# A change to a kernel

A Trainium2 kernel in raw Bass. Each change is traced through the code before it is run; then its result is given, and at the end why.

## The inputs

From the reference program:

~~~python
D_MODEL = 1024
BATCH = 1
SEQ = 256
DEPTH = 2
N_MIXERS = 2
N_POOL_LAYERS = (DEPTH + 1) // 2
N_MLA_LAYERS = DEPTH // 2
POOL_WINDOWS = (2, 4, 8, 16)
N_POOL_GROUPS = len(POOL_WINDOWS)
POOL_GROUP = D_MODEL // N_POOL_GROUPS
N_HEADS = D_MODEL // 128
QK_NOPE_DIM = 128
QK_ROPE_DIM = 64
V_HEAD_DIM = 128
Q_LORA_RANK = 3 * D_MODEL // 8
KV_LORA_RANK = D_MODEL // 8
QK_HEAD_DIM = QK_NOPE_DIM + QK_ROPE_DIM
ROPE_THETA = 10000.0
Q_BLOCK = 128
D_FF = ((8 * D_MODEL // 3 + 255) // 256) * 256
RMS_EPS = 1e-6
DEPTH_2 = 1
MEM_LEN = 256
NSA_HEADS = 8
NSA_KV_HEADS = 2
NSA_HEAD_DIM = 64
NSA_REP = NSA_HEADS // NSA_KV_HEADS
CMP_BLOCK = 32
CMP_STRIDE = 16
SEL_BLOCK = 64
N_SELECT = 16
WINDOW = 512
NSA_WIDTH = NSA_HEADS * NSA_HEAD_DIM
KV_WIDTH = NSA_KV_HEADS * NSA_HEAD_DIM
GMLP_WIDTH = 256
GMLP_GROUPS = 4
GMLP_CHUNK = 128
CONV_WIDTH = 256
CONV_TAPS = 31
MIX_WIDTH = NSA_WIDTH + GMLP_WIDTH + CONV_WIDTH
IN_WIDTH = sum(IN_SPLITS)
XATTN_HEADS = 4
D_FF_2 = 2816
def setup_inputs(seed=0):
    out = dict(first_inputs(seed))
    for name, value in second_inputs(seed + 1).items():
        if name != "x":
            out[name + "_2"] = value
    return out
def setup_inputs(seed=0):
    import zlib
    import numpy as np
    out = dict(_drawn_inputs(seed))
    spreads = {}
    factors = {'norm_mix': 2.823,
     'norm_ffn': 2.699,
     'pool_scale': 2.942,
     'mla_q_norm': 8.0,
     'mla_kv_norm': 8.0,
     'mix_norm_g_2': 3.068,
     'gmlp_ln_g_2': 8.0,
     'gmlp_ln_b_2': 8.0,
     'gmlp_bs_2': 8.0,
     'conv_dw_b_2': 3.306,
     'conv_ln_g_2': 5.937,
     'conv_ln_b_2': 7.751,
     'mix_out_g_2': 3.68,
     'xattn_norm_g_2': 8.0,
     'mem_norm_g_2': 8.0,
     'ffn_norm_g_2': 4.936,
     'ffn_dw_b_2': 5.005,
     'final_norm_g_2': 2.894}
    for name, (base, spread) in spreads.items():
        noise = np.random.default_rng([zlib.crc32(name.encode()), seed]).standard_normal(out[name].shape)
        drawn = base * np.exp(spread * noise) if base else spread * noise
        out[name] = __import__('jax').numpy.asarray(drawn.astype(out[name].dtype))
    for name, factor in factors.items():
        out[name] = (out[name] * factor).astype(out[name].dtype)
    return out
~~~

## The kernel

This version passes the check below. Parts that the changes do not touch are left out, as marked.

~~~python
from contextlib import ExitStack
import numpy as np
import concourse.bass as bass
from concourse import mybir
F32 = mybir.dt.float32
F32R = mybir.dt.float32r
I32 = mybir.dt.int32
ACT = mybir.ActivationFunctionType
ALU = mybir.AluOpType
AX = mybir.AxisListType
P = 128
SEQ = 256
NT = SEQ // P
D = 1024
KD = D // P
# ... lines 16 to 26 left out
ROPE = 64
# ... lines 28 to 35 left out
NSA_HEADS = 8
DH = 64
GROUPS = 2
REP = NSA_HEADS // GROUPS
NSA_SCALE = float(DH) ** -0.5
CMP_BLOCK = 32
CMP_STRIDE = 16
NCMP = (SEQ - CMP_BLOCK) // CMP_STRIDE + 1
CMP_KT = CMP_BLOCK * DH // P
GW = 256
GG = 4
CW_ = 256
TAPS = 31
PAD = TAPS - 1
XHEADS = 4
QUERY_BANK = (5, 1, 0, 1)
XHD = D // XHEADS
XSCALE = float(XHD) ** -0.5
# ... lines 54 to 62 stand in the diff
C_QN, C_KVN = 32, 35
C_MIXN, C_MOUT, C_XN, C_MEMN, C_FN2 = 36, 44, 52, 60, 68
C_CDB = 76
C_CDW = 78
C_PE = C_CDW + 2 * TAPS
# ... lines 68 to 72 left out
K_ID = 0
K_MASK = K_ID + P
# ... lines 75 to 82 stand in the diff
    c[:, K_ID:K_ID + P] = np.eye(P, dtype=np.float32)
    causal = np.where(np.arange(P)[None, :] <= np.arange(P)[:, None], 0.0, NEG).astype(np.float32)
# ... lines 85 to 87 left out
    end = np.arange(NCMP) * CMP_STRIDE + CMP_BLOCK - 1
    ok = (end[None, None, :] <= t[:, :, None]).transpose(1, 0, 2).reshape(P, NT * NCMP)
    c[:, K_CB:K_CB + NT * NCMP] = np.where(ok, 0.0, NEG)
    c[:, K_C01:K_C01 + NT * NCMP] = ok
# ... lines 92 to 99 stand in the diff
        for tok in range(SEQ):
            lo = max(0, tok - win + 1)
# ... lines 102 to 173 left out
def build(nc, w, consts, bands, out):
    blocks = weight_blocks(w)
    names = [b[0] for b in blocks]
    at = {name: names.index(name) for name in names}
# ... lines 178 to 188 left out
    with ExitStack() as ctx:
        def sb(name, shape, dt=F32):
            return ctx.enter_context(nc.sbuf_tensor(name, shape, dt))
        def sem(name):
            return ctx.enter_context(nc.semaphore(name))
# ... lines 194 to 199 left out
        mh = sb("mh", [P, KD, SEQ], F32R)
        ml = sb("ml", [P, KD, SEQ], F32R)
# ... lines 202 to 207 left out
        con = sb("con", [P, NCONST])
# ... lines 209 to 224 left out
        def at_(name, shape, dt=F32, off=None):
            if off is not None:
                cursor[0] = off
            n = 4
            for d in shape[1:]:
                n *= d
            t = nc.alloc_sbuf_tensor_at(name, shape, dt, offset=base + cursor[0])
            cursor[0] += (n + 31) // 32 * 32
            assert cursor[0] <= REGION - 32, (name, cursor[0])
            return t
# ... lines 235 to 257 left out
        XN = 9 * D * 4
# ... lines 259 to 273 left out
        qt = at_("qt", [P, REP, SEQ], off=0)
        kvc = at_("kvc", [P, 2, SEQ])
        vsw = at_("vsw", [P, NT, 2 * P])
        x4 = at_("x4", [P, 2, GROUPS, SEQ])
        fl = at_("fl", [P, 2, CMP_KT, GROUPS, NCMP])
        cw1 = at_("cw1", [P, 2, CMP_KT, DH])
# ... lines 280 to 286 stand in the diff
        gate = at_("gate", [P, NT, 24])
        glf = at_("glf", [24, SEQ])
        acc2 = at_("acc2", [P, HALF])
        yn = at_("yn", [P, NT, D], off=XN)
        e1 = at_("e1", [P, HALF])
# ... lines 292 to 298 stand in the diff
        lst = at_("lst", [P, 64])
        x4_flat = x4[:, :, :, :].rearrange("p a g s -> p (a g s)")
        vg, uu = [x4_flat[:, i * HALF:(i + 1) * HALF].rearrange("p (t c) -> p t c", t=NT) for i in range(2)]
        pct = kvc[:, 0, :]
        ws = acc2[:, :]
        cm = [cw1[:, 0, :, :].rearrange("p k d -> p (k d)")[:, 240 * i:240 * i + 240] for i in range(4)]
# ... lines 305 to 308 left out
        bank = [ctx.enter_context(nc.psum_tensor(f"bank{i}", [P, HALF], F32)) for i in range(8)]
# ... lines 310 to 342 left out
        z_out, ksw_zero = sem("z_out"), sem("ksw_zero")
        z_params = sem("z_params")
        z_ws, ws_loaded, ws_cut = sem("z_ws"), sem("ws_loaded"), sem("ws_cut")
# ... lines 346 to 352 stand in the diff
                                                        sem("vn_done"), sem("mix_mm"), sem("gy_done"))
        ycs_t, cvln_done, cv_a, cy_done = sem("ycs_t"), sem("cvln_done"), sem("cv_a"), sem("cy_done")
        sc_mm, cm_e, pc_done, pc_t, pc_out = (sem("sc_mm"), sem("cm_e"), sem("pc_done"), sem("pc_t"),
                                             sem("pc_out"))
        mask_cut, acc_out, y_nsa = sem("mask_cut"), sem("acc_out"), sem("y_nsa")
        o_cmp, comp_in = sem("o_cmp"), sem("comp_in")
        n_mm, n_max, n_exp, n_t, n_out = sem("n_mm"), sem("n_max"), sem("n_exp"), sem("n_t"), sem("n_out")
        o_all, y_sq, y_rs, y_scaled = sem("o_all"), sem("y_sq"), sem("y_rs"), sem("y_scaled")
# ... lines 361 to 378 left out
        def _(sp):
            def load(n):
                _, _, parts = blocks[n]
                if n >= 3:
                    sp.wait_ge(hi_done, n - 2)
                    sp.wait_ge(lo_done, n - 2)
                for v, (ks, cs_), src in parts:
                    sp.dma_start(v(raw[n % 3])[:, ks, cs_], src).then_inc(raw_full[n % 3], 32 // len(parts))
            def ffn(layer):
# ... lines 388 to 390 left out
                def load_gu(s, j, n):
                    slot = raw[s][:, :].rearrange("p (k h c) -> p k h c", k=KD, h=2)
                    sp.wait_ge(hi_done, n - 2)
# ... lines 394 to 397 left out
                def load_d(s, j, m):
                    if not isinstance(m, int) or m >= 3:
                        sp.wait_ge(d_lo, m - 2)
                    sp.dma_start(draw[s][:, :], dn[bass.ds(j * P, P), :]).then_inc(d_full[s], 16)
                for j in range(3):
                    load_gu((n0 + j) % 3, j, n0 + j)
                sp.wait_ge(region_free, layer + 1)
# ... lines 405 to 413 left out
            for t in range(NT):
                sp.dma_start(xt[:, t, :], x_dram[:, t, :]).then_inc(x_loaded, 16)
# ... lines 416 to 431 left out
            def load_rows(part, signal):
                for i, r, src in part:
                    sp.dma_start(prow[i][r:r + src.shape[0], :], src).then_inc(signal, 16)
            load_rows(rows[:EARLY_ROWS], rows_loaded)
            sp.dma_start(memt[:, :, :], mem_dram).then_inc(mem_loaded, 16)
            load_rows(rows[EARLY_ROWS:], late_rows_loaded)
            n = 1
            while n < NB:
                if names[n].startswith("ffn"):
# ... lines 441 to 446 stand in the diff
                for c in range(2):
                    cs_ = slice(c * HALF, (c + 1) * HALF)
                    sp.wait_ge(scaled, NT + 2 * t + c + 1)
                    sp.dma_start(out_dram[:, t, cs_], xn[:, t, cs_]).then_inc(stored, 16)
            sp.wait_ge(stored, 16 * 2 * NT)
        @block.scalar
        def _(act):
            junk_writer = [None]
            def junk_for(signal, count, width):
                if junk_writer[0] is not None:
                    act.wait_ge(*junk_writer[0])
                junk_writer[0] = (signal, count)
                return junk[:, 0:width]
# ... lines 460 to 470 left out
            def squares(q, src, ready, first):
                for t in range(NT):
                    for c in range(2):
                        if ready is not None:
                            act.wait_ge(ready, first + 2 * t + c)
                        act.activation(junk_for(sq_done, 4 * q + 2 * t + c + 1, HALF),
                                       src[:, t, c * HALF:(c + 1) * HALF], ACT.Square, scale=ROOT_D,
                                       accum_out=ss[:, q, t, c:c + 1]).then_inc(sq_done, 1)
# ... lines 479 to 485 left out
            def mem_block(i):
                n = at[f"mem{i}"]
                act.wait_ge(block_used, n + 1)
                src = bank[7][:, :].rearrange("p (a s) -> p a s", a=2)
                if i < 4:
                    dst = km[:, 2 * i:2 * i + 2, :]
                else:
                    dst = vm[:, :, (i - 4) * 256:(i - 3) * 256]
                act.activation(dst, src, ACT.Copy).then_inc(mem_out, 1)
            def after(name):
                hi(at[name] + 3)
            def ffn(layer, before):
# ... lines 498 to 502 left out
                def step(j, i, jj):
# ... lines 504 to 510 left out
                    if layer == 2:
                        for half, dst in ((0, cg[s]), (1, cu[s])):
                            c2 = C_DW + 2 * NF2 + half * STEPS
                            cb = C_DW + 3 * NF2 + half * STEPS
                            act.activation(dst[:, :], b[:, half * SEQ:(half + 1) * SEQ], ACT.Identity,
                                           scale=col[:, bass.ds(j + c2, 1)],
# ... lines 517 to 551 left out
            act.dma_start(posi[:, :], w["positions"].rearrange("a (t p) -> p (a t)", p=P),
                          allow_slow_non_contiguous=True).then_inc(pos_loaded, 16)
# ... lines 554 to 588 left out
            for t in range(NT):
                act.activation(junk_for(mla_sq, t + 1, QLR), ds[:, t, 0:QLR], ACT.Square,
                               accum_out=mst[:, 0, 0, t:t + 1]).then_inc(mla_sq, 1)
# ... lines 592 to 596 left out
            for t in range(NT):
                act.activation(junk_for(mla_sq, t + 3, KVR), ds[:, t, QLR:QLR + KVR], ACT.Square,
                               accum_out=mst[:, 0, 1, t:t + 1]).then_inc(mla_sq, 1)
            after("down2")
            for f in range(4):
                act.wait_ge(cq_t, f // 2 + 1)
                act.activation(xh[:, f, :], bank[4 + f // 2][:, (f % 2) * SEQ:(f % 2 + 1) * SEQ], ACT.Copy,
                               scale=col[:, C_QN + f:C_QN + f + 1]).then_inc(cq_hi, 1)
# ... lines 605 to 676 left out
            act.activation(wst[:, :, :].rearrange("p g t -> p (g t)"), bank[0][:, :], ACT.Copy).then_inc(ws_out, 1)
            act.wait_ge(block_used, at["z_ksw"] + 1)
            act.wait_ge(ksw_zero, 1)
            for g in range(GROUPS):
                rows_ = slice(g * DH, (g + 1) * DH)
                ins = act.activation(ksw[rows_, g, :, :].rearrange("p a s -> p (a s)"), bank[6][rows_, :], ACT.Copy)
            ins.then_inc(z_out, 1)
            after("z_ksw")
            def nsa_exp(b, g):
                t, br, j0, n = BATCHES[b]
                keys = (t + 1) * P
                act.wait_ge(n_max, b + 1)
                if b >= 1:
                    act.wait_ge(n_t, 2 * (b - 1) + g + 1)
                for j in range(n):
                    h = g * REP + j0 + j
                    act.activation(s2[g][:, j * keys:(j + 1) * keys], bank[g][:, j * keys:(j + 1) * keys], ACT.Exp,
                                   scale=NSA_SCALE, bias=nst[:, 1, t, br, h:h + 1],
                                   accum_out=nst[:, 2, t, br, h:h + 1]).then_inc(n_exp, 1)
            def nsa_pt(b, g):
                act.wait_ge(n_t, 2 * b + g + 1)
                if b >= 1:
                    act.wait_ge(o_all, 2 * (b - 1) + g + 1)
                act.activation(p2[g], bank[6][:, :], ACT.Copy).then_inc(n_out, 1)
            def gelu_square(i):
                act.wait_ge(block_used, at[("z_v", "z_u")[i]] + 1)
                act.wait_ge(*((hc_done, 1) if i == 0 else (gz_d, 3)))
                act.activation(e1[:, :], bank[3][:, :], ACT.Square).then_inc(gz_a, 1)
            def gelu_tanh(i):
                act.wait_ge(gz_d, 3 * i + 2)
                act.activation(e1[:, :], e2[:, :], ACT.Tanh, scale=GELU_S).then_inc(gz_a, 1)
            nsa_exp(0, 0)
            act.wait_ge(block_used, at["z_vsw"] + 1)
            act.activation(vsw[:, :, :].rearrange("p a s -> p (a s)"), bank[7][:, :], ACT.Copy).then_inc(z_out, 1)
            after("z_vsw")
            nsa_exp(0, 1)
            act.wait_ge(block_used, at["z_gl"] + 1)
            act.activation(glf[:, :], bank[3][0:24, 0:SEQ], ACT.Tanh, scale=0.5).then_inc(gl_a, 1)
# ... lines 715 to 724 stand in the diff
            nsa_pt(0, 1)
            nsa_exp(1, 1)
            gelu_square(0)
            nsa_pt(1, 0)
# ... lines 729 to 733 left out
            act.wait_ge(cmp_mm, 1)
            hs = bank[2][0:DH, 0:60]
            act.activation(hg[:, 0, :], hs, ACT.Square).then_inc(cmp_a, 1)
            act.wait_ge(cmp_d, 2)
            act.activation(hg[:, 1, :], hg[:, 2, :], ACT.Tanh, scale=GELU_S).then_inc(cmp_a, 1)
            nsa_pt(2, 0)
            nsa_exp(3, 0)
            gelu_square(1)
            nsa_pt(2, 1)
            gelu_tanh(1)
# ... lines 744 to 792 stand in the diff
            split_t(7, xh, C_XN, 0)
            after(f"wout{WOUT_ORDER[3]}")
            def x_q(h):
                act.wait_ge(block_used, at[f"xq{h}"] + 1)
                act.activation(qx[:, 2 * h:2 * h + 2, :].rearrange("p a s -> p (a s)"), bank[QUERY_BANK[h]][:, :], ACT.Copy) \
# ... lines 798 to 835 left out
        def _(dve):
# ... lines 837 to 977 left out
            def after(name):
                lo(at[name] + 3)
# ... lines 980 to 1078 left out
            for i in range(2, 4):
                if i == 2:
                    dve.wait_ge(v_mm, 3)
                else:
                    dve.wait_ge(block_used, at["ukv"] + 1)
# ... lines 1084 to 1117 left out
            residual(2, block_used, at["wo3"] + 1)
            dve.sem_inc(region_free, 1)
            norm(4, 4, C_FFN + 8)
            after("wo3")
            ffn(1, "mem3")
# ... lines 1123 to 1130 stand in the diff
            split_t(5, xh, xl, C_MIXN, 0)
            after("mem5")
            times_rstd()
            after("z_a")
            dve.wait_ge(z_out, 1)
# ... lines 1136 to 1139 left out
            def conv(first, last):
                for k, c in VECTOR_TAPS[first:last]:
                    tap = col[:, C_CDW + 2 * k + c:C_CDW + 2 * k + c + 1]
                    if k == 0:
                        ins = dve.tensor_scalar(yc[:, 0, :], hc[:, 0, 0:SEQ], tap, col[:, C_CDB:C_CDB + 1],
                                                ALU.mult, ALU.add)
                    else:
                        if (k - 1, c) in VECTOR_TAPS:
                            dve.wait_ge(cv_tap, VECTOR_TAPS.index((k - 1, c)) + 1)
                        else:
                            dve.wait_ge(cv_tap_pool, k)
                        ins = dve.scalar_tensor_tensor(out=yc[:, c, :], in0=hc[:, c, k:k + SEQ], scalar=tap,
                                                       in1=yc[:, c, :], op0=ALU.mult, op1=ALU.add)
                    ins.then_inc(cv_tap, 1)
            def nsa_max(b):
                t, br, j0, n = BATCHES[b]
                dve.wait_ge(n_mm, b + 1)
                for g in range(GROUPS):
                    a = g * REP + j0
                    ins = dve.tensor_reduce(nst[:, 0, t, br, a:a + n], bank[g][:, :].rearrange("p (j s) -> p j s", j=n),
                                            AX.X, ALU.max)
                then(ins)
                top, bias = [nst[:, i, t, br, :].rearrange("p (g j) -> p g j", g=GROUPS)[:, :, j0:j0 + n] for i in (0, 1)]
                dve.tensor_scalar(bias, top, -NSA_SCALE, None, ALU.mult).then_inc(n_max, 1)
            def gelu_in(i):
                dve.wait_ge(gz_a, 2 * i + 1)
                dve.tensor_scalar(e3[:, :], e1[:, :], GELU_C, 1.0, ALU.mult, ALU.add).then_inc(gz_d, 1)
                dve.wait_ge(gz_d, 3 * i + 1)
                dve.tensor_tensor(e2[:, :], e3[:, :], bank[3][:, :], ALU.mult).then_inc(gz_d, 1)
            def gelu_out(i):
                dve.wait_ge(gz_a, 2 * i + 2)
                dve.scalar_tensor_tensor(out=(vg, uu)[i], in0=e1[:, :].rearrange("p (t c) -> p t c", t=NT), scalar=1.0,
                                         in1=bank[3][:, :].rearrange("p (t c) -> p t c", t=NT), op0=ALU.add,
                                         op1=ALU.mult).then_inc(gz_d, 1)
                dve.wait_ge(gz_d, 3 * i + 3)
            gv = gate[:, :, :].rearrange("p t (h b) -> p t b h", b=3)
            def acc_evict(t, br):
                dve.wait_ge(o_all, (2, 4, 8, 12)[2 * t + br])
                r = nst[:, 3, t, br, :]
                then(dve.reciprocal(r, nst[:, 2, t, br, :]))
                then(dve.tensor_tensor(r, r, gv[:, t, 1 + br, :], ALU.mult))
                r = r.rearrange("p (h d) -> p h d", d=1).to_broadcast([P, NSA_HEADS, DH])
                dst = (yn[:, t, 0:HALF], acc2[:, :])[br]
                dve.tensor_tensor(dst.rearrange("p (h d) -> p h d", d=DH),
                                  bank[4 + br][:, :].rearrange("p (h d) -> p h d", d=DH), r, ALU.mult) \
                   .then_inc(acc_out, 1)
                if br == 1:
                    dve.wait_ge(acc_out, 2 * t + 2)
                    return dve.tensor_tensor(yn[:, t, 0:HALF], yn[:, t, 0:HALF], acc2[:, :], ALU.add)
            def comp_add(t):
                dve.wait_ge(o_cmp, t + 1)
# ... lines 1191 to 1197 left out
            conv(12, 18)
            after("z_ksw")
            nsa_max(0)
            conv(18, 24)
# ... lines 1202 to 1212 stand in the diff
                              [list(x4[:, a, :, :].ap[0]), [2, CMP_KT], [SEQ, GROUPS], [CMP_STRIDE, NCMP]])
                pe_ = col[:, C_PE + a * CMP_KT:C_PE + (a + 1) * CMP_KT]
                pe_ = bass.AP(pe_.tensor, pe_.offset, [list(pe_.ap[0]), [1, CMP_KT], [0, GROUPS], [0, NCMP]])
# ... lines 1216 to 1222 stand in the diff
            for t in range(NT):
                dve.bn_stats(lst[:, 6 * t:6 * t + 6], vg[:, t, :])
            then(dve.memset(lst[:, 60:61], 0.0))
            for t in range(NT):
# ... lines 1227 to 1241 stand in the diff
            for t in range(NT):
                then(dve.tensor_scalar(vg[:, t, :], vg[:, t, :], lst[:, 12 + 2 * t:13 + 2 * t], lst[:, 20 + t:21 + t],
                                       ALU.subtract, ALU.mult))
            then(dve.tensor_tensor(vg, vg, lng[:, 0, 0:1, :].to_broadcast([P, NT, GW]), ALU.mult))
            dve.tensor_tensor(vg, vg, lng[:, 0, 1:2, :].to_broadcast([P, NT, GW]), ALU.add).then_inc(vn_done, 1)
            then(acc_evict(0, 1))
# ... lines 1248 to 1255 stand in the diff
                return ap.rearrange("p (t h n) -> p t h n", t=NT, h=NSA_HEADS)
            def m2(ap):
                return ap.rearrange("p (a n) -> p a n", n=NCMP)
            def over_heads(c0):
                return con[:, c0:c0 + NT * NCMP].rearrange("p (t a n) -> p t a n", t=NT, a=1) \
                    .to_broadcast([P, NT, NSA_HEADS, NCMP])
            def per_row(ap):
                return ap.rearrange("p (a b) -> p a b", b=1).to_broadcast([P, NT * NSA_HEADS, NCMP])
            mx = lst[:, 24:24 + 16]
# ... lines 1265 to 1279 stand in the diff
            then(dve.tensor_scalar(mx, mx, TINY, None, ALU.max))
            then(dve.reciprocal(mx, mx))
# ... lines 1282 to 1296 stand in the diff
            for t in range(NT):
                then(dve.tensor_scalar(e3[:, t * GW:(t + 1) * GW], bank[3][:, t * GW:(t + 1) * GW],
                                       lst[:, 40 + 2 * t:41 + 2 * t], lst[:, 44 + t:45 + t], ALU.subtract,
                                       ALU.mult))
            then(dve.tensor_tensor(e3v, e3v, lng[:, 1, 0:1, :].to_broadcast([P, NT, GW]), ALU.mult))
            dve.tensor_tensor(e2v, e3v, lng[:, 1, 1:2, :].to_broadcast([P, NT, GW]), ALU.add) \
               .then_inc(cvln_done, 1)
# ... lines 1304 to 1309 stand in the diff
            dve.sem_inc(y_nsa, 1)
            dve.wait_ge(y_rs, 1)
            for t in range(NT):
# ... lines 1313 to 1319 stand in the diff
            for t in range(NT):
                dve.wait_ge(y_rs, 2 + t)
# ... lines 1322 to 1327 stand in the diff
            normalise(7)
            split_t(7, xh, xl, C_XN, 0)
# ... lines 1330 to 1368 left out
        def _(pool):
# ... lines 1370 to 1409 left out
            inverse_rms(5)
            inverse_rms_after_norm()
# ... lines 1412 to 1418 stand in the diff
                .then_inc(ws_loaded, 16)
            pool.wait_ge(ws_loaded, 16)
            w3 = ws.rearrange("p (g s) -> p g s", g=GG)
            pool.affine_select(out=w3, in_=w3, compare_op=ALU.is_ge, fill=0.0, base=0,
                               pattern=[[0, GG], [-1, P]], channel_multiplier=1).then_inc(ws_cut, 1)
            def conv(k0, k1):
                for k in range(k0, k1):
                    tap = col[:, C_CDW + 2 * k + 1:C_CDW + 2 * k + 2]
                    if k == 0:
                        ins = pool.tensor_scalar(yc[:, 1, :], hc[:, 1, 0:SEQ], tap, col[:, C_CDB + 1:C_CDB + 2],
                                                 ALU.mult, ALU.add)
                    else:
                        pool.wait_ge(cv_tap_pool, k)
                        pool.tensor_scalar(tapped[:, :], hc[:, 1, k:k + SEQ], tap, None, ALU.mult) \
                            .then_inc(tapped_done, 1)
                        pool.wait_ge(tapped_done, k)
                        ins = pool.tensor_tensor(yc[:, 1, :], yc[:, 1, :], tapped[:, :], ALU.add)
                    ins.then_inc(cv_tap_pool, 1)
            def layer_norm_rstd(i, src, dst):
                pool.wait_ge(vn_done, 2 if i == 0 else 5)
# ... lines 1439 to 1447 left out
            pool.wait_ge(y_sq, 4)
            then(pool.tensor_scalar(lst[:, 56:60], lst[:, 34:38], 1.0 / 256, 4.0 * EPS, ALU.mult, ALU.add))
            pool.tensor_tensor(lst[:, 50:54], lst[:, 56:60], mhalf[:, 0:4], ALU.pow).then_inc(y_rs, 1)
            for t in range(NT):
                pool.wait_ge(y_sq, 5 + t)
# ... lines 1453 to 1463 left out
        def _(pe):
# ... lines 1465 to 1516 left out
            def mem_block(i, between=None):
                if i > 0:
                    pe.wait_ge(mem_out, i)
                if i < 4:
                    columns(f"mem{i}", 7, mh, ml, between)
                else:
                    tokens(f"mem{i}", 7, 2 * P, mh, ml)
# ... lines 1524 to 1539 left out
            def ffn(layer, e):
# ... lines 1541 to 1543 left out
                def first_up():
                    pe.wait_ge(lo_done, n0 + 1)
                    for of_lo in (False, True):
                        for k in range(KD):
                            pe.wait_ge(t_lo if of_lo else t_hi, KD * e + k + 1)
                            for half in range(2):
                                o = bank[4 + half][:, of_lo * SEQ:(of_lo + 1) * SEQ]
                                a = (2 * k + half) * P
                                for w_ in ((wh,) if of_lo else (wh, wl)):
                                    ins = pe.matmul(o, w_[n0 % 3][:, a:a + P], (xl if of_lo else xh)[:, k, :],
                                                    start=not of_lo and k == 0 and w_ is wh, stop=True,
                                                    skip_group_check=True)
# ... lines 1556 to 1577 left out
                def down_part(jj, t, c, first, last):
                    s = (m0 + jj) % 3
                    return three(bank[2 * t + c][:, :], hh[s][:, t * P:(t + 1) * P], hl[s][:, t * P:(t + 1) * P],
                                 dh[s][:, c * HALF:(c + 1) * HALF], dl[s][:, c * HALF:(c + 1) * HALF],
                                 first, last, skip_group_check=True)
# ... lines 1583 to 1628 left out
            for k in range(KD):
# ... lines 1630 to 1636 left out
                ins = pe.matmul(b[:, o + P:o + P + EDGE], xt[:, 0, ks], bandr[:, e0:e0 + EDGE], start=False, stop=True,
                                skip_group_check=True)
# ... lines 1639 to 1808 left out
            def tokens_half(name, b, t, a_hi, a_lo):
                h_, l_ = weights(name, KD, 2 * P)
                for k in range(KD):
                    ins = three(bank[b][:, t * 2 * P:(t + 1) * 2 * P], a_hi[:, k, t * P:(t + 1) * P],
                                a_lo[:, k, t * P:(t + 1) * P], h_[:, k, :], l_[:, k, :], k == 0, k == KD - 1)
                if t == 1:
                    ins.then_inc(block_used, 1)
# ... lines 1816 to 1835 left out
            def nsa_pv(b, g):
# ... lines 1837 to 1840 left out
                for j in range(n):
                    h = g * REP + j0 + j
                    for kt in range(t + 1):
                        i = j * (t + 1) + kt
                        c = br * P + g * DH
                        ins = pe.matmul(bank[4 + br][:, h * DH:(h + 1) * DH], p2[g][:, i * P:(i + 1) * P],
                                        vsw[:, kt, c:c + DH], start=(g, j0 + j, kt) == (0, 0, 0), stop=kt == t,
                                        skip_group_check=True)
# ... lines 1849 to 1883 left out
            pe.wait_ge(z_out, 6)
# ... lines 1885 to 1890 left out
            pe.wait_ge(z_ws, 48)
# ... lines 1892 to 1895 left out
            ins.then_inc(cmp_mm, 1)
            nsa_turn(1, 1)
            nsa_pv(1, 0)
            pe.wait_ge(gz_d, 3)
# ... lines 1900 to 1903 left out
            tokens_half("z_u", 3, 1, xh, xl)
# ... lines 1905 to 1950 stand in the diff
            for t in range(NT):
                pe.transpose(bank[2][0:120, t * P:(t + 1) * P], cm[3][:, t * 120:(t + 1) * 120], ident).then_inc(pc_t, 1)
# ... lines 1953 to 1972 stand in the diff
            pe.wait_ge(y_scaled, 6)
            turn(yn, 4, range(4))
# ... lines 1975 to 2062 left out
~~~

## The check

Each version is built for the chip and then run in the instruction-level simulator with its race detector on. The run must end, and the outputs must be finite and agree with the reference within bounds. A version can fail by a data race, a semaphore race, a deadlock, NaN or inf, wrong values, a read of memory that it has not written, or a refusal by the build. The simulator fills memory that was never written with NaN and refuses most reads of bytes that still belong to an earlier tile.

## Change 1, to the kernel above

~~~diff
--- before.py
+++ after.py
@@ -54,9 +54,8 @@
 GELU_C = 0.044715
 GELU_S = float(np.sqrt(2.0 / np.pi))
 WOUT_ORDER = (2, 3, 0, 1)
-POOL_TAPS = 25
-VECTOR_TAPS = ([(k, 0) for k in range(POOL_TAPS)]
-               + [(k, c) for k in range(POOL_TAPS, TAPS) for c in range(2)])
+POOL_TAPS = 18
+VECTOR_TAPS = [(k, 0) for k in range(TAPS)] + [(k, 1) for k in range(POOL_TAPS, TAPS)]
 BATCHES = ((0, 0, 0, 4), (0, 1, 0, 4), (1, 0, 0, 2), (1, 0, 2, 2), (1, 1, 0, 2), (1, 1, 2, 2))
 HEADS_DONE = [sum(GROUPS * x[3] for x in BATCHES[:b]) for b in range(len(BATCHES) + 1)]
 C_MIX0, C_MIX1, C_FFN = 0, 8, 16
@@ -75,8 +74,8 @@
 K_CB = K_MASK + 3 * P
 K_C01 = K_CB + NT * NCMP
 K_INV = K_C01 + NT * NCMP
-K_SEL = K_INV + ROPE // 2
-NCONST = K_SEL + GW
+K_BLK = K_INV + ROPE // 2
+NCONST = K_BLK + NSA_HEADS
 NPOOL = NG * P + NG * EDGE + NG * P
 def constants():
     c = np.zeros((P, NCONST), np.float32)
@@ -92,8 +91,8 @@
     theta = np.float32(10000.0)
     power = np.arange(0, ROPE, 2, dtype=np.float32) / np.float32(ROPE)
     c[:, K_INV:K_INV + ROPE // 2] = (np.float32(1.0) / (theta ** power).astype(np.float32))[None, :]
-    for g in range(GG):
-        c[g, K_SEL + g * GW // GG:K_SEL + (g + 1) * GW // GG] = 1.0
+    for h in range(NSA_HEADS):
+        c[h * NCMP:(h + 1) * NCMP, K_BLK + h] = 0.5
     bands = np.zeros((P, NPOOL), np.float32)
     full = np.zeros((NG, SEQ, SEQ), np.float64)
     for g, win in enumerate(POOL_WINDOWS):
@@ -280,7 +279,7 @@
         cw2 = at_("cw2", [DH, 2, DH])
         hg = at_("hg", [DH, 4, 2 * GROUPS * NCMP])
         kcm = at_("kcm", [P, GROUPS, NCMP])
-        vcs = at_("vcs", [NCMP, GROUPS, DH])
+        hvr = at_("hvr", [DH, NSA_HEADS * NCMP])
         vbd = at_("vbd", [P, NSA_HEADS * DH])
         hc = at_("hc", [P, 2, PAD + SEQ])
         yc = at_("yc", [P, 2, SEQ])
@@ -292,7 +291,7 @@
         e2 = at_("e2", [P, HALF])
         e3 = at_("e3", [P, HALF])
         wst = at_("wst", [P, GG, P])
-        bsr = at_("bsr", [GG, P])
+        bsc = at_("bsc", [P, GG])
         lng = at_("lng", [P, 2, 2, GW])
         p2 = [gain[:, g * HALF:(g + 1) * HALF] for g in range(GROUPS)]
         nst = at_("nst", [P, 4, NT, 2, NSA_HEADS])
@@ -346,7 +345,7 @@
         hc_done, cv_tap, cv_tap_pool = sem("hc_done"), sem("cv_tap"), sem("cv_tap_pool")
         shifted, fl_done, cmp_mm, cmp_a, cmp_d, cmp_out = (sem("shifted"), sem("fl_done"), sem("cmp_mm"),
                                                          sem("cmp_a"), sem("cmp_d"), sem("cmp_out"))
-        vbd_zero, vbd_set = sem("vbd_zero"), sem("vbd_set")
+        kcm_zero, vbd_set = sem("kcm_zero"), sem("vbd_set")
         gl_a, gl_t, gl_done = sem("gl_a"), sem("gl_t"), sem("gl_done")
         gz_a, gz_d = sem("gz_a"), sem("gz_d")
         ws_t, ws_out, ln_rs, vn_done, mix_mm, gy_done = (sem("ws_t"), sem("ws_out"), sem("ln_rs"),
@@ -441,6 +440,12 @@
                     ffn(int(names[n][3:]))
                     n += STEPS
                 else:
+                    if n == at["z_kcvc"] + 6:
+                        sp.wait_ge(z_out, 6)
+                        for g in range(GROUPS):
+                            rows_ = slice(g * DH, (g + 1) * DH)
+                            sp.dma_start(x4[0:DH, :, g, :], kvc[rows_, :, :]).then_inc(shifted, 16)
+                            sp.dma_start(x4[DH:P, :, g, 0:SEQ - 1], kvc[rows_, :, 1:SEQ]).then_inc(shifted, 16)
                     load(n)
                     n += 1
             for t in range(NT):
@@ -715,10 +720,6 @@
             after("z_gl")
             act.wait_ge(block_used, at["z_kcvc"] + 1)
             act.activation(kvc[:, :, :].rearrange("p a s -> p (a s)"), bank[2][:, :], ACT.Copy).then_inc(z_out, 1)
-            act.wait_ge(z_out, 6)
-            for g in range(GROUPS):
-                act.dma_start(x4[0:DH, :, g, :], kvc[g * DH:(g + 1) * DH, :, :]).then_inc(shifted, 16)
-                act.dma_start(x4[DH:P, :, g, 0:SEQ - 1], kvc[g * DH:(g + 1) * DH, :, 1:SEQ]).then_inc(shifted, 16)
             nsa_pt(0, 0)
             nsa_exp(1, 0)
             after("z_kcvc")
@@ -744,49 +745,45 @@
             nsa_exp(3, 1)
             after("z_u")
             act.wait_ge(cmp_mm, 2)
-            act.wait_ge(vbd_zero, 1)
+            act.wait_ge(kcm_zero, 1)
             for g in range(GROUPS):
                 rows_ = slice(g * DH, (g + 1) * DH)
                 ins = act.activation(kcm[rows_, g, :], bank[2][rows_, 64:64 + NCMP], ACT.Copy, scale=0.5)
             ins.then_inc(cmp_out, 1)
-            act.activation(vcs[:, :, :], bank[2][0:NCMP, 128:256].rearrange("n (g d) -> n g d", g=GROUPS), ACT.Copy,
-                           scale=0.5).then_inc(cmp_out, 1)
-            act.wait_ge(cmp_out, 2)
-            for h in range(NSA_HEADS):
-                act.dma_start(vbd[h * NCMP:(h + 1) * NCMP, h * DH:(h + 1) * DH], vcs[:, h // REP, :]) \
-                   .then_inc(vbd_set, 16)
+            def y_squares(s, a, b):
+                for t in range(NT):
+                    act.activation(junk_for(y_sq, 2 * s + t - 1, b - a), yn[:, t, a:b], ACT.Square,
+                                   accum_out=lst[:, 32 + 2 * s + t:33 + 2 * s + t]).then_inc(y_sq, 1)
             nsa_pt(3, 0)
             nsa_exp(4, 0)
+            nsa_pt(3, 1)
+            nsa_exp(4, 1)
             act.wait_ge(cm_e, 1)
             act.activation(cm[1], cm[0], ACT.Exp, scale=NSA_SCALE).then_inc(cm_e, 1)
-            nsa_pt(3, 1)
-            nsa_exp(4, 1)
             nsa_pt(4, 0)
+            nsa_exp(5, 0)
+            act.wait_ge(gy_done, GG)
+            y_squares(1, 512, 768)
             mem_block(6)
-            after("mem6")
-            nsa_exp(5, 0)
             nsa_pt(4, 1)
             nsa_exp(5, 1)
             act.wait_ge(pc_t, NT)
             act.activation(pct[0:120, :], bank[2][0:120, 0:SEQ], ACT.Copy).then_inc(pc_out, 1)
             act.wait_ge(cvln_done, 1)
             act.activation(e1[:, :], e2[:, :], ACT.Tanh, scale=0.5).then_inc(cv_a, 1)
+            after("mem6")
             nsa_pt(5, 0)
-            act.wait_ge(gy_done, 2)
             act.wait_ge(cy_done, 1)
-            for s, (a, b) in ((1, (512, 768)), (2, (768, 1024))):
-                for t in range(NT):
-                    act.activation(junk_for(y_sq, 2 * s + t - 1, b - a), yn[:, t, a:b], ACT.Square,
-                                   accum_out=lst[:, 32 + 2 * s + t:33 + 2 * s + t]).then_inc(y_sq, 1)
-            mem_block(7)
-            after("mem7")
+            y_squares(2, 768, 1024)
             nsa_pt(5, 1)
             split_t(6, xh, C_MOUT, 0, range(4, KD))
+            mem_block(7)
             for t in range(NT):
                 act.wait_ge(y_nsa, t + 1)
                 act.activation(junk_for(y_sq, 5 + t, HALF), yn[:, t, 0:HALF], ACT.Square,
                                accum_out=lst[:, 32 + t:33 + t]).then_inc(y_sq, 1)
             split_t(6, xh, C_MOUT, 4, range(4), 4)
+            after("mem7")
             for i in WOUT_ORDER[:3]:
                 after(f"wout{i}")
             squares(7, xt, res_done, 17)
@@ -1123,8 +1120,7 @@
             residual(3, down_done, 3 + 2 * STEPS)
             dve.wait_ge(gain_loaded, 16)
             times_gain()
-            dve.memset(kcm[:, :, :], 0.0)
-            dve.memset(vbd[:, :], 0.0).then_inc(vbd_zero, 1)
+            dve.memset(kcm[:, :, :], 0.0).then_inc(kcm_zero, 1)
             dve.memset(hc[:, :, 0:PAD], 0.0)
             normalise(6)
             after("mem4")
@@ -1202,11 +1198,12 @@
             after("z_vsw")
             conv(24, 26)
             after("z_gl")
-            nsa_max(1)
             dve.wait_ge(gl_t, 1)
             dve.tensor_scalar(gate[:, :, :], bank[3][:, SEQ:SEQ + NT * 24].rearrange("p (t c) -> p t c", t=NT), 1.0, 0.5,
                               ALU.add, ALU.mult).then_inc(gl_done, 1)
             dve.wait_ge(gl_done, 1)
+            nsa_max(1)
+            conv(26, 30)
             dve.wait_ge(shifted, 64)
             for a in range(2):
                 src = bass.AP(x4[:, a, :, :].tensor, x4[:, a, :, :].offset,
@@ -1216,7 +1213,7 @@
                 dve.tensor_tensor(fl[:, a, :, :, :], src, pe_, ALU.add).then_inc(fl_done, 1)
             dve.wait_ge(fl_done, 2)
             after("z_kcvc")
-            conv(26, 29)
+            conv(30, 31)
             gelu_in(0)
             nsa_max(2)
             gelu_out(0)
@@ -1227,15 +1224,23 @@
                 dve.bn_aggr(lst[:, 12 + 2 * t:14 + 2 * t], lst[:, 6 * t:6 * t + 6]).then_inc(vn_done, 1)
             acc_evict(0, 0)
             after("z_v")
-            conv(29, 33)
+            conv(31, 36)
             dve.wait_ge(cmp_a, 1)
             hs = bank[2][0:DH, 0:60]
             dve.tensor_scalar(hg[:, 3, :], hg[:, 0, :], GELU_C, 1.0, ALU.mult, ALU.add).then_inc(cmp_d, 1)
             dve.wait_ge(cmp_d, 1)
             dve.tensor_tensor(hg[:, 2, :], hg[:, 3, :], hs, ALU.mult).then_inc(cmp_d, 1)
             dve.wait_ge(cmp_a, 2)
-            dve.scalar_tensor_tensor(out=hg[:, 3, :], in0=hg[:, 1, :], scalar=1.0, in1=hs, op0=ALU.add,
-                                     op1=ALU.mult).then_inc(cmp_d, 1)
+            half = GROUPS * NCMP
+            dve.scalar_tensor_tensor(out=hg[:, 3, 0:half], in0=hg[:, 1, 0:half], scalar=1.0, in1=hs[:, 0:half],
+                                     op0=ALU.add, op1=ALU.mult).then_inc(cmp_d, 1)
+            def per_head(ap):
+                return ap.rearrange("p (a n) -> p a n", a=1).to_broadcast([DH, REP, NCMP])
+            for g in range(GROUPS):
+                c = half + g * NCMP
+                dve.scalar_tensor_tensor(out=hvr[:, g * REP * NCMP:(g + 1) * REP * NCMP]
+                                         .rearrange("p (a n) -> p a n", a=REP), in0=per_head(hg[:, 1, c:c + NCMP]),
+                                         scalar=1.0, in1=per_head(hs[:, c:c + NCMP]), op0=ALU.add, op1=ALU.mult)                    .then_inc(cmp_d, 1)
             nsa_max(3)
             dve.wait_ge(ln_rs, 1)
             dve.wait_ge(z_params, 64)
@@ -1248,8 +1253,22 @@
             gelu_in(1)
             gelu_out(1)
             after("z_u")
-            conv(33, len(VECTOR_TAPS))
+            conv(36, len(VECTOR_TAPS))
+            dve.wait_ge(cmp_mm, 2)
+            dve.tensor_tensor(vbd[0:120, :].rearrange("p (h d) -> p h d", d=DH),
+                              bank[2][0:120, SEQ:SEQ + DH].rearrange("p (h d) -> p h d", h=1)
+                              .to_broadcast([120, NSA_HEADS, DH]),
+                              con[0:120, K_BLK:K_BLK + NSA_HEADS].rearrange("p (h d) -> p h d", d=1)
+                              .to_broadcast([120, NSA_HEADS, DH]), ALU.mult).then_inc(vbd_set, 1)
             nsa_max(4)
+            dve.wait_ge(mix_mm, 1)
+            dve.wait_ge(z_ws, 48)
+            for g in range(GG):
+                c = g * GW // GG
+                dve.scalar_tensor_tensor(out=yn[:, :, 512 + c:512 + c + GW // GG],
+                                         in0=bank[3][:, :].rearrange("p (t c) -> p t c", t=NT)[:, :, c:c + GW // GG],
+                                         scalar=bsc[:, g:g + 1], in1=uu[:, :, c:c + GW // GG], op0=ALU.add,
+                                         op1=ALU.mult).then_inc(gy_done, 1)
             n240 = NT * NSA_HEADS * NCMP
             dve.wait_ge(sc_mm, 1)
             def m3(ap):
@@ -1265,15 +1284,11 @@
             for g in range(GROUPS):
                 bias = con[:, K_CB:K_CB + NT * NCMP].rearrange("p (t a n) -> p t a n", t=NT, a=1) \
                     .to_broadcast([P, NT, REP, NCMP])
-                c = g * n240 // GROUPS
-                sc_g = bank[2][:, c:c + n240 // GROUPS].rearrange("p (t h n) -> p t h n", t=NT, h=REP)
+                sc_g = bank[2][:, 0:n240].rearrange("p (t h g n) -> p t h g n", t=NT, h=REP, g=GROUPS)[:, :, :, g, :]
                 then(dve.tensor_tensor(m3(cm[2])[:, :, g * REP:(g + 1) * REP, :], sc_g, bias, ALU.add))
             then(dve.tensor_reduce(mx, m2(cm[2]), AX.X, ALU.max))
             dve.tensor_tensor(m2(cm[0]), m2(cm[2]), per_row(mx), ALU.subtract).then_inc(cm_e, 1)
-            dve.wait_ge(mix_mm, 1)
-            for t in range(NT):
-                dve.tensor_tensor(yn[:, t, 512:768], bank[3][:, t * GW:(t + 1) * GW], uu[:, t, :],
-                                  ALU.mult).then_inc(gy_done, 1)
+            nsa_max(5)
             dve.wait_ge(cm_e, 2)
             then(dve.tensor_tensor(m3(cm[2]), m3(cm[1]), over_heads(K_C01), ALU.mult))
             then(dve.tensor_reduce(mx, m2(cm[2]), AX.X, ALU.add))
@@ -1282,15 +1297,13 @@
             then(dve.tensor_tensor(mx.rearrange("p (t h) -> p t h", t=NT), mx.rearrange("p (t h) -> p t h", t=NT),
                                    gv[:, :, 0, :], ALU.mult))
             dve.tensor_tensor(m2(cm[3]), m2(cm[2]), per_row(mx), ALU.mult).then_inc(pc_done, 1)
-            nsa_max(5)
-            acc_evict(1, 0)
             dve.wait_ge(ycs_t, 1)
             for t in range(NT):
                 dve.bn_stats(lst[:, 6 * t:6 * t + 6], bank[3][:, t * CW_:(t + 1) * CW_])
             then(dve.memset(lst[:, 60:61], 0.0))
             for t in range(NT):
                 dve.bn_aggr(lst[:, 40 + 2 * t:42 + 2 * t], lst[:, 6 * t:6 * t + 6]).then_inc(vn_done, 1)
-            after("mem6")
+            acc_evict(1, 0)
             dve.wait_ge(ln_rs, 2)
             e3v = e3[:, :].rearrange("p (t c) -> p t c", t=NT)
             e2v = e2[:, :].rearrange("p (t c) -> p t c", t=NT)
@@ -1304,6 +1317,7 @@
             dve.wait_ge(cv_a, 1)
             dve.scalar_tensor_tensor(out=yn[:, :, 768:1024], in0=e1[:, :].rearrange("p (t c) -> p t c", t=NT),
                                      scalar=1.0, in1=e2v, op0=ALU.add, op1=ALU.mult).then_inc(cy_done, 1)
+            after("mem6")
             for t in range(NT):
                 ins = comp_add(t)
                 ins.then_inc(comp_in, 1)
@@ -1313,7 +1327,6 @@
                 for i, a, b in ((1, 512, 768), (2, 768, 1024)):
                     dve.tensor_scalar(yn[:, t, a:b], yn[:, t, a:b], lst[:, 48 + 2 * i + t:49 + 2 * i + t], None,
                                       ALU.mult).then_inc(y_scaled, 1)
-            after("mem7")
             dve.wait_ge(comp_in, NT)
             acc_evict(1, 1).then_inc(y_nsa, 1)
             split_t(6, xh, xl, C_MOUT, 0, range(4, KD))
@@ -1322,6 +1335,7 @@
                 dve.tensor_scalar(yn[:, t, 0:HALF], yn[:, t, 0:HALF], lst[:, 48 + t:49 + t], None, ALU.mult) \
                    .then_inc(y_scaled, 1)
             split_t(6, xh, xl, C_MOUT, 4, range(4), 4)
+            after("mem7")
             for i in WOUT_ORDER[:2]:
                 after(f"wout{i}")
             residual(4, block_used, at[f"wout{WOUT_ORDER[3]}"] + 1)
@@ -1412,7 +1426,7 @@
             pool.wait_ge(down_done, 3 + 2 * STEPS)
             pool.dma_start(cw1[:, :, :, :], w["cmp_w1_2"][0].rearrange("a (k p) d -> p a k d", p=P)).then_inc(z_ws, 16)
             pool.dma_start(cw2[:, :, :], w["cmp_w2_2"][0].rearrange("a p d -> p a d")).then_inc(z_ws, 16)
-            pool.dma_start(bsr[:, :], w["gmlp_bs_2"][0]).then_inc(z_ws, 16)
+            pool.dma_start(bsc[:, :], w["gmlp_bs_2"][0].rearrange("g t -> t g"),allow_slow_non_contiguous=True).then_inc(z_ws, 16)
             for i, name in enumerate(("gmlp_ln_g_2", "gmlp_ln_b_2", "conv_ln_g_2", "conv_ln_b_2")):
                 pool.dma_start(lng[:, i // 2, i % 2, :], w[name][0:1, :].to_broadcast([P, GW])).then_inc(z_params, 16)
             pool.dma_start(ws.rearrange("p (g s) -> p g s", g=GG), w["gmlp_ws_2"][0].rearrange("g t s -> t g s")) \
@@ -1905,46 +1919,42 @@
             nsa_turn(2, 1)
             nsa_pv(2, 0)
             tokens_half("mem6", 7, 0, mh, ml)
-            pe.wait_ge(cmp_d, 3)
+            pe.wait_ge(cmp_d, 5)
             for g in range(GROUPS):
                 pe.matmul(bank[2][g * DH:(g + 1) * DH, 64:64 + NCMP], cw2[:, 0, :], hg[:, 3, g * NCMP:(g + 1) * NCMP],
                           start=True, stop=True)
-            for g in range(GROUPS):
-                ins = pe.matmul(bank[2][0:NCMP, 128 + g * DH:128 + (g + 1) * DH],
-                                hg[:, 3, 30 + g * NCMP:30 + (g + 1) * NCMP], cw2[:, 1, :], start=True, stop=True)
+            ins = pe.matmul(bank[2][0:120, SEQ:SEQ + DH], hvr[:, :], cw2[:, 1, :], start=True, stop=True)
             ins.then_inc(cmp_mm, 1)
             nsa_pv(2, 1)
             nsa_scores(4)
             nsa_turn(3, 0)
-            pe.wait_ge(cmp_out, 2)
-            for g in range(GROUPS):
-                for t, j in ((t, j) for t in range(NT) for j in range(REP)):
-                    c = ((g * NT + t) * REP + j) * NCMP
-                    ins = pe.matmul(bank[2][:, c:c + NCMP], qt[:, j, t * P:(t + 1) * P], kcm[:, g, :], start=True, stop=True)
-            ins.then_inc(sc_mm, 1)
+            pe.wait_ge(vn_done, 3)
+            pe.wait_ge(gz_d, 6)
+            for g in range(GG):
+                c = g * GW // GG
+                ins = pe.matmul(bank[3][:, :].rearrange("p (t c) -> p t c", t=NT)[:, :, c:c + GW // GG], wst[:, g, :],
+                                vg[:, :, c:c + GW // GG], start=True, stop=True, skip_group_check=True)
+            ins.then_inc(mix_mm, 1)
             nsa_turn(3, 1)
             nsa_pv(3, 0)
-            pe.wait_ge(vn_done, 3)
-            pe.wait_ge(gz_d, 6)
-            for t in range(NT):
-                pe.matmul(bank[3][:, t * GW:(t + 1) * GW], bsr[:, :], con[0:GG, K_SEL:K_SEL + GW], start=True, stop=False,
-                          skip_group_check=True)
-                for g in range(GG):
-                    o = t * GW + g * GW // GG
-                    ins = pe.matmul(bank[3][:, o:o + GW // GG], wst[:, g, :], vg[:, t, g * GW // GG:(g + 1) * GW // GG], start=False,
-                                    stop=g == GG - 1, skip_group_check=True)
-            ins.then_inc(mix_mm, 1)
+            pe.wait_ge(cmp_out, 1)
+            pe.wait_ge(vbd_set, 1)
+            for t, j in ((t, j) for t in range(NT) for j in range(REP)):
+                c = (t * REP + j) * GROUPS * NCMP
+                ins = pe.matmul(bank[2][:, c:c + GROUPS * NCMP], qt[:, j, t * P:(t + 1) * P],
+                                kcm[:, :, :].rearrange("p g n -> p (g n)"), start=True, stop=True)
+            ins.then_inc(sc_mm, 1)
             nsa_pv(3, 1)
             nsa_scores(5)
             nsa_turn(4, 0)
-            tokens_half("mem6", 7, 1, mh, ml)
-            pe.wait_ge(gy_done, 2)
+            pe.wait_ge(gy_done, GG)
             pe.wait_ge(cv_tap, len(VECTOR_TAPS))
             for t in range(NT):
                 for c in range(2):
                     ins = pe.transpose(bank[3][:, t * CW_ + c * P:t * CW_ + (c + 1) * P],
                                        yc[:, c, t * P:(t + 1) * P], ident)
             ins.then_inc(ycs_t, 1)
+            tokens_half("mem6", 7, 1, mh, ml)
             nsa_turn(4, 1)
             nsa_pv(4, 0)
             pe.wait_ge(pc_done, 1)
@@ -1953,20 +1963,21 @@
             pe.wait_ge(mem_out, 7)
             tokens_half("mem7", 7, 0, mh, ml)
             nsa_pv(4, 1)
+            def nsa_comp(t):
+                pe.matmul(bank[2 + t][:, :], pct[0:120, t * P:(t + 1) * P], vbd[0:120, :], start=True, stop=True) \
+                  .then_inc(o_cmp, 1)
             nsa_turn(5, 0)
-            tokens_half("mem7", 7, 1, mh, ml)
+            pe.wait_ge(pc_out, 1)
+            nsa_comp(0)
             nsa_turn(5, 1)
             nsa_pv(5, 0)
-            pe.wait_ge(pc_out, 1)
             pe.wait_ge(cvln_done, 1)
-            pe.wait_ge(vbd_set, 16 * NSA_HEADS)
-            for t in range(NT):
-                pe.matmul(bank[2 + t][:, :], pct[0:120, t * P:(t + 1) * P], vbd[0:120, :], start=True, stop=True) \
-                  .then_inc(o_cmp, 1)
+            nsa_comp(1)
             nsa_pv(5, 1)
             pe.wait_ge(comp_in, NT)
             pe.wait_ge(y_scaled, 4)
             turn(yn, 0, range(4, KD))
+            tokens_half("mem7", 7, 1, mh, ml)
             pe.wait_ge(t_lo, KD * 6 + 4)
             row_block("wout2", 2, xh, xl, True, False, (1,), False)
             row_block("wout3", 3, xh, xl, False, False, (1,), False)
~~~

### Trace

1. Hunks in order.
- Taps: `POOL_TAPS` 25 to 18, `VECTOR_TAPS` reordered. `K_SEL` becomes `K_BLK` (8 columns of 0.5 blocks).
- `vcs` becomes `hvr` [64, 120]; `bsr` becomes `bsc` [P, 4]; `vbd_zero` becomes `kcm_zero`.
- The x4 shift DMAs (`shifted`) move from ACT to SP, before load `z_kcvc`+6.
- ACT: the `vcs`/`vbd` DMAs go; `y_squares` is split into s=1 (after `gy_done` GG) and s=2 (after `cy_done`); the `mem6`/`mem7` work moves.
- DVE: the `kcm` memset is alone; `nsa_max(1)` follows the gate; `hvr` is built, raising `cmp_d` to 5; `vbd` is formed from bank 2; the gMLP product is four instructions with `bsc`; score columns are regrouped; `nsa_max(5)` comes before the `cm_e` 2 wait; `acc_evict(1, 0)` and the `after` calls move.
- Pool: `bsc` load. PE: one matmul into bank 2 columns 256:320, the mix earlier on bank 3, scores as N=30, `nsa_comp` split.

2. Taps. `VECTOR_TAPS` has 31 + 13 = 44 entries. First trip of the tail is (18,1) at index 31: (17,1) is absent, so `dve.wait_ge(cv_tap_pool, k)` waits for 18, the number of increments from pool taps 0..17. Next, (19,1) waits for `cv_tap` 32, the count after index 31. Last, (30,1) at index 43 waits for 43. PE waits for 44. The printed slices 12:18:24:26:30:31:36:44 join. The pool's calls of `conv` are left out.

3. Shift DMAs on SP. Can SP wait for `z_out` 6 for ever? Load `z_kcvc`+5 needs `hi_done` and `lo_done` at `z_kcvc`+3. If blocks `z_gl` and `z_kcvc` are neighbours, those come from `after("z_gl")` on ACT and DVE. ACT's comes before the `kvc` copy, and DVE's comes before `dve.wait_ge(shifted, 64)`. Four DMAs give 64. `fl` reads up to column 224 + 30 = 254, and DMA writes columns 0..254. No cycle appears in the printed lines; the place of `gl_t` on PE is left out.

4. Compressed values. `cmp_d` runs 1, 2, 3 (half), 4 and 5 (`hvr` for g=0, 1), and PE waits for 5. `hvr` columns are (h, n), 8·15 = 120. Row h·15+n of the product is multiplied by the mask `K_BLK + h'`, 0.5 only for h'=h. All of `vbd[0:120, :]` is written, so the lost memset leaves no NaN. Each DVE instruction has one PSUM input. Scores wait for `cmp_out` 1 and `vbd_set` 1 before they overwrite bank 2. One hazard stays: ACT reads bank 2 for `kcm` and DVE reads bank 2 for `vbd`, both after `cmp_mm` 2. The Trainium skill's PSUM page counts even two reads of one bank and quadrant by different engines as a collision; whether the check does is not shown. This stays possible.

5. Scores. Column c = (t·4+j)·30 + g·15 + n; last c is 7·30 = 210, end 240. `kcm` is zeroed outside each group's partitions, so one K=128 matmul gives both groups. The view "(t h g n)" matches.

6. gMLP. `bsc[t, g]` is a per-partition scalar, the same bias as the old matmul with `K_SEL`. The four `start=True` matmuls clear bits only and write disjoint columns, so data stays. `gz_d` 6 and `vn_done` 3 guard bank 3 and `vg`; DVE waits for `z_ws` 48, which covers `bsc`.

7. Slot chain on ACT. `nsa_exp(4, 0)` and `nsa_exp(4, 1)` need `n_max` 5 and `n_t` 7, 8, all before `cm_e`. `nsa_scores(5)` then has batch 4's exps available, so `nsa_max(5)`, placed after the `cm_e` 1 increment, can end. `nsa_exp(5, 0)` waits for `n_max` 6 and `n_t` 9. No cycle in these lines.

8. Moved `y_squares(1, 512, 768)`. It writes `accum_out=lst[:, 32 + 2 * s + t:33 + 2 * s + t]`, so s=1 gives `lst` columns 34 and 35. Who else owns them at that time? `mx = lst[:, 24:24 + 16]` covers columns 24..39. Does DVE still use `mx`? After `dve.wait_ge(cm_e, 2)` it runs `tensor_reduce(mx, ..., ALU.add)`, the TINY max, `reciprocal(mx, mx)`, the gate product and `per_row(mx)` up to `pc_done`.

9. Is anything ordering the two? ACT raises `cm_e` to 2 itself, then passes: `nsa_pt(4, 0)` with `n_t` 9 and `o_all` 7; `nsa_exp(5, 0)` with `n_max` 6 and `n_t` 9; `gy_done` 4. DVE raises `n_max` 6 in `nsa_max(5)`, before its `cm_e` 2 wait. It raises `gy_done` 4 earlier still, before `sc_mm`. PE's `nsa_turn(4, 0)` and `nsa_pv(3, 0)` come before its `pc_done` wait. The `junk_for` wait names an earlier ACT accumulation. So no wait on ACT's path follows any `mx` instruction after `cm_e` 2.

10. What the old order had: `act.wait_ge(pc_t, NT)` and `act.wait_ge(cy_done, 1)` stood before both squares, and both follow `pc_done`. The new s=1 call stands before `pc_t`; only s=2 (columns 36, 37) keeps that protection. On columns 34 and 35 ACT's writes and DVE's reads and writes are therefore unordered. Either a probability scale for t=1, heads 2 and 3 is replaced by a sum of squares, or DVE overwrites the sum that the pool later reads in `lst[:, 34:38]`.

11. Remaining places. `nsa_comp(0)` writes bank 2 after `pc_out` 1, whose read came last there. `nsa_comp(1)` writes bank 3 after `cvln_done`, when DVE has read it. The `bn_stats` slots 0..11 and aggregates 40..43 lie outside `mx`.

12. Weighing. The missing order on `lst[:, 34:36]` between ACT's accumulator writes and DVE's `mx` chain holds on every schedule, since no semaphore links them, and a race detector should meet it before any output comparison. The bank 2 double read comes sooner but is only a possible complaint, and would fall in the same class. Forecast: a data race.

Verdict before the run: it fails with a data race (chance of passing: 5 in 100).

### Result

The version failed with a data race.

~~~text
PsumBankConflict: PSUM bank conflict (core 0): DVE READ(bank2) and the earlier Activation READ(bank2) both use PSUM bank 2, partitions 0-31, and nothing orders them: the earlier instruction is Activation instruction #405 and engine DVE is only synchronized with Activation instructions through #404.
Prior Instruction I-1420 : ACT Activation wait:S[kcm_zero]>=1 out=[dt.float32@kcm_118_set:[[30, 64], [1, 15]]] in=[dt.float32@bank2_set+64:[[512, 64], [1, 15]], 0, 0.5, 0] func=ActivationFunctionType.Copy 
Current Instruction I-2952 : DVE TensorTensor wait:S[cmp_mm]>=2 out=[dt.float32@vbd_120_set:[[512, 120], [1, 512]]] in=[dt.float32@bank2_set+256:[[512, 120], [0, 8], [1, 64]], dt.float32@con_set+604:[[612, 120], [1, 8], [0, 64]]] op=AluOpType.mult  update:S[vbd_set]++1
~~~

## Trying a fix

Step 4 named it: ACT #405, copying bank 2 into `kcm`, and the DVE `vbd` product share partitions 0-31 after `cmp_mm` 2; DVE knows ACT through #404. DVE must wait for `cmp_out` 1. Steps 8-10's `lst` columns 34:36 need `pc_done` 1 on ACT.

~~~diff
--- before.py
+++ after.py
@@ -764,4 +764,5 @@
             nsa_exp(5, 0)
             act.wait_ge(gy_done, GG)
+            act.wait_ge(pc_done, 1)
             y_squares(1, 512, 768)
             mem_block(6)
@@ -1256,4 +1257,5 @@
             conv(36, len(VECTOR_TAPS))
             dve.wait_ge(cmp_mm, 2)
+            dve.wait_ge(cmp_out, 1)
             dve.tensor_tensor(vbd[0:120, :].rearrange("p (h d) -> p h d", d=DH),
                               bank[2][0:120, SEQ:SEQ + DH].rearrange("p (h d) -> p h d", h=1)
~~~

`cmp_out` rises on the second `kcm` copy, so both ACT reads of bank 2 end before DVE reads it. `pc_done` follows the last use of `mx`, before ACT writes columns 34 and 35. New waits could close a cycle, but ACT's `cmp_out` path needs only `n_max` 4, and DVE reaches `pc_done` from `cm_e` 2 and `n_max` 6, both available earlier. Left-out pool and PE lines remain the risk; a pass is likely. Chance of passing: 82 in 100.

The patched version passed the check.

The run confirms that both waits together end the reported conflict and add no deadlock; it was not run on a chip. The patch cures the pair on bank 2. The `pc_done` wait was not tested alone; it orders `y_squares(1, 512, 768)` after the `mx` chain. "needs only `n_max` 4" is false: printed waits there include `n_t` 6 and `cmp_mm` 2.

## Why change 1 failed

The deciding rule goes by bank and 32-partition quadrant, so disjoint columns do not excuse two reads; the check enforces it, and the Trainium skill's PSUM page states it. Before the change ACT alone evacuated this result, `kcm` and then `vcs`, in its own order. By that page a chip would be harmed whenever the reads overlap in time: `PSUM_COLLISION`, and mostly wrong data for the readers.

The trace in hindsight. The leading cause was not the reported one: step 12 put `lst[:, 34:36]` first. Step 4 had the reported pair, its shared wait and the page's rule, but left it open.

False in step 12: the bank 2 double read "is only a possible complaint". No wait orders the pair, so it is unordered on every schedule. The result settles step 4's doubt whether the check counts two reads.

Steps 8 to 10 describe a second fault that the printed lines support. The failing run stopped before it could show, and the patched version orders those columns through `pc_done`, so no run reported it.

Step 3's block order rested on left-out lines.

To carry over. When two engines use one PSUM bank and share a 32-partition quadrant of it, check that one engine waits for the other's completion, even if both only read and their columns are disjoint. When an `accum_out` moves earlier, check which scratch columns are still live there.
